# A change to a kernel

A Trainium2 kernel in Tile. Each change is traced through the code before it is run; then its result is given, and at the end why.

## The inputs

From the reference program:

~~~python
D_MODEL = 1024
BATCH = 1
SEQ = 1024
DEPTH = 2
DEC_BATCH = 8
DEC_SEQ = 8
PAST_LEN = 8192
PAGE_SIZE = 128
N_EVEN = (DEPTH + 1) // 2
N_ODD = DEPTH // 2
POOL_WINDOWS = (2, 4, 8, 16)
N_POOL_GROUPS = len(POOL_WINDOWS)
D_POOL = D_MODEL // 2
POOL_GROUP = D_POOL // N_POOL_GROUPS
POOL_BUF = max(POOL_WINDOWS) - 1
D_CONF = D_MODEL // 2
CONF_WIDTH = 31
D_GCONV = D_MODEL
GCONV_WIDTH = 3
D_FF = 2816
FFN_CONV_WIDTH = 3
N_MEM = 256
N_MEM_HEADS = 4
MEM_HEAD_DIM = D_MODEL // N_MEM_HEADS
RMS_EPS = 1e-6
LN_EPS = 1e-5
NORM_MIX_PRE, NORM_MIX_POST, NORM_X_PRE, NORM_X_POST, NORM_FFN_PRE, NORM_FFN_POST, NORM_MEM = range(7)
N_NORMS = 7
kernel_name = 'hybrid_pool_conformer_shortconv_decoder_step'
~~~

The reference program's inputs, by name, type and shape:

~~~text
x_prompt: float32 [1, 1024, 1024]
x_sample: float32 [8, 8, 1024]
state_pool: float32 [1, 8, 15, 512]
state_conf: float32 [1, 8, 30, 512]
state_gconv: float32 [1, 8, 2, 1024]
state_ffn: float32 [2, 8, 2, 2816]
cache_mem_k: float32 [2, 8, 256, 4, 256]
cache_mem_v: float32 [2, 8, 256, 4, 256]
mem_prompt: float32 [1, 256, 1024]
norm_gains: float32 [2, 7, 1024]
w_in_even: float32 [1, 1024, 1536]
w_pool: float32 [1, 4, 128, 128]
pool_scale: float32 [1, 512]
conf_w: float32 [1, 31, 512]
conf_b: float32 [1, 512]
conf_ln_g: float32 [1, 512]
conf_ln_b: float32 [1, 512]
w_out_even: float32 [1, 1024, 1024]
w_in_odd: float32 [1, 1024, 3072]
gconv_w: float32 [1, 3, 1024]
w_out_odd: float32 [1, 1024, 1024]
w_mem_q: float32 [2, 1024, 1024]
w_mem_k: float32 [2, 1024, 1024]
w_mem_v: float32 [2, 1024, 1024]
w_mem_o: float32 [2, 1024, 1024]
w_ffn_gate: float32 [2, 1024, 2816]
w_ffn_up: float32 [2, 1024, 2816]
ffn_conv_w: float32 [2, 3, 2816]
ffn_conv_b: float32 [2, 2816]
w_ffn_down: float32 [2, 2816, 1024]
~~~

## The kernel

This version passes the check below. Parts that the changes do not touch are left out, as marked.

~~~python
import concourse.bass as bass
import concourse.tile as tile
from concourse import mybir
F32 = mybir.dt.float32
F32R = mybir.dt.float32r
AF = mybir.ActivationFunctionType
ALU = mybir.AluOpType
AX = mybir.AxisListType
P = 128
D = 1024
KC = 8
NP = 512
NS = 64
N2 = NP + NS
HB = N2 // 2
NF = 22
WINDOWS = (2, 4, 8, 16)
PB = 15
CW = 31
NH = 4
DH = 256
NM = 256
NB = 8
ZS = NS
RMS_EPS = 1e-6
LN_EPS = 1e-5
MIX_PRE, MIX_POST, X_PRE, X_POST, FFN_PRE, FFN_POST, MEM = range(7)
CONST_COLS = {}
def _lay_consts():
    off = 0
    for name, n in (
        ("gain", 2 * 7 * 8), ("conf_w", 4 * CW), ("conf_b", 4), ("ln_g", 4), ("ln_b", 4),
        ("pool_scale", 4), ("gconv_w", 8 * 3), ("ffn_w", 2 * NF * 3), ("ffn_b", 2 * NF),
        ("corr", 4 * PB), ("ident", P),
    ):
        CONST_COLS[name] = (off, n)
        off += n
    return off
N_CONST = _lay_consts()
class Half:
    def __init__(self, i):
        self.i = i
        self.n = NP if i == 0 else N2
        if i == 0:
            self.banks = [(0, NP)]
        else:
            self.banks = [(0, HB), (HB, HB)]
        if i == 0:
            self.pieces = [(0, 0, NP, 0, "p")]
        else:
            self.pieces = [(0, 0, HB, 0, "p"), (1, 0, NP - HB, HB, "p"), (1, NP - HB, NS, NP, "s")]
def extent(ap):
    a = ap.ap
    n = 0
    for stride, size in a[1:] if ap.space != bass.MemoryType.DRAM else a:
        n += stride * (size - 1)
    return ap.offset, ap.offset + n + 1
class Times:
    FIXED = {"vector": 70, "scalar": 93, "gpsimd": 145}
    RATE = {"vector": 1.045, "scalar": 0.836, "gpsimd": 2.11}
    def __init__(self):
        self.free = {"tensor": 0.0, "vector": 0.0, "scalar": 0.0, "gpsimd": 0.0, "sync": 0.0, "dma": 0.0}
        self.written = {}
        self.last = {}
        self.floor = {}
        self.rings = {}
    def ready(self, ap):
        parts = self.written.get(ap.tensor.name)
        if not parts:
            return 0.0
        lo, hi = extent(ap)
        return max([t for l, h, t in parts if l < hi and lo < h], default=0.0)
    def tile(self, ap, ring, n):
        r = self.rings.setdefault(ring, [])
        if len(r) == n:
            self.floor[ap.tensor.name] = self.last.get(r.pop(0), 0.0)
        r.append(ap.tensor.name)
        return ap
    def note(self, ap, t):
        name = ap.tensor.name
        lo, hi = extent(ap)
        parts = self.written.setdefault(name, [])
        parts[:] = [p for p in parts if not (lo <= p[0] and p[1] <= hi)]
        parts.append((lo, hi, t))
        self.last[name] = max(self.last.get(name, 0.0), t)
    def run(self, engine, ns, outs, ins):
        t = self.free[engine]
        for a in ins:
            t = max(t, self.ready(a) + 60)
        for a in outs:
            t = max(t, self.ready(a), self.floor.get(a.tensor.name, 0.0))
        if engine == "sync":
            self.free["sync"] = t + 60
            t = self.free["dma"] = max(self.free["dma"], t + 1500) + ns
        else:
            t += ns
            self.free[engine] = t
        for a in ins:
            self.last[a.tensor.name] = max(self.last.get(a.tensor.name, 0.0), t)
        for a in outs:
            self.note(a, t)
class Engine:
    def __init__(self, tk, name):
        self.times, self.name = tk.times, name
        self.eng = getattr(tk.tc.nc, name)
    def cost(self, op, out, ins, kw):
        n = 1
        for d in out.shape[1:]:
            n *= d
        if op == "dma_start" and self.name != "sync":
            return 1100
        if self.name == "sync":
# ... lines 113 to 132 left out
    def __getattr__(self, op):
        f = getattr(self.eng, op)
        def call(*args, **kw):
            aps = [a for a in args if hasattr(a, "tensor")]
            outs = [kw["out"]] if "out" in kw else [aps.pop(0)]
            if "accum_out" in kw:
                outs.append(kw["accum_out"])
            ins = aps + [a for k, a in kw.items() if k not in ("out", "accum_out") and hasattr(a, "tensor")]
            r = f(*args, **kw)
            self.times.run(self.name, self.cost(op, outs[0], ins, kw), outs, ins)
            return r
        return call
class Core:
    def __init__(self, tk):
        for name in ("tensor", "vector", "scalar", "gpsimd", "sync"):
            setattr(self, name, Engine(tk, name))
class Slot:
    def __init__(self, tk, shape, dt, name):
        self.t = tk.S.tile(list(shape), dt, tag="s", name=name)
        self.name, self.live, self.freed, self.times = name, tk.live, tk.freed, tk.times
        self.live[name] = self.live.get(name, 0) + 1
        if self.freed and sum(self.live.values()) + len(self.freed) > NSLOT["s"]:
            self.times.floor[self.t.tensor.name] = self.freed.pop(0)
    def __del__(self):
        self.live[self.name] -= 1
        self.freed.append(self.times.last.get(self.t.tensor.name, 0.0))
    def __getitem__(self, i):
        return self.t[i]
class Chunks:
    def __init__(self, tk, n, name):
        self.tk, self.n, self.name = tk, n, name
        self.slots = [None] * 4
    def __getitem__(self, c):
        if self.slots[c // 2] is None:
            self.slots[c // 2] = self.tk.s([P, 2, self.n], F32, self.name)
        return self.slots[c // 2][:, c % 2, :]
    def pair(self, i):
        self[2 * i]
        return self.slots[i].t
    def all(self):
        for i in range(4):
            self.pair(i)
        return self
    def clear(self):
        self.slots = [None] * 4
class Ops:
    def __init__(self, tk, n, name):
        self.tk, self.n, self.name = tk, n, name
        self.slots = [None] * KC
    def __getitem__(self, c):
        if self.slots[c] is None:
            self.slots[c] = self.tk.s([P, 2, self.n], F32R, self.name)
        return self.slots[c].t
    def clear(self):
        self.slots = [None] * KC
class Thread:
    def __init__(self, name):
        self.name = name
        self.bg = []
        self.gen = None
        self.want = None
        self.phase = 0
        self.reserve = 0
        self.keep = 0
class Trunk:
    def __init__(self, tc, t, pools):
        self.tc, self.t = tc, t
        self.times = Times()
        self.live, self.freed = {}, []
        self.slow = []
        self.nc = Core(self)
        self.S, self.T, self.W, self.B, self.C, self.R = pools
        self.halves = [Half(0), Half(1)]
        self.order, self.raw, self.ready = [], [], []
        self.n_load = self.n_split = self.n_used = 0
    @property
    def now(self):
        return self.times.free["tensor"]
    def idle(self, ns):
        self.times.free["tensor"] += ns
    def slack(self, engine):
        while self.times.free[engine] - self.now > BACKLOG:
            yield "step"
    def after(self, *aps, margin=0):
        while self.now < max(self.times.ready(a) for a in aps) + margin:
            yield "step"
    def pipe(self, n, stages, cond=None, src=None):
        done = [0] * len(stages)
        times = [[0.0] * n for _ in stages]
        while done[-1] < n:
            some = False
            for i in reversed(range(len(stages))):
                c = done[i]
                if c >= n or (i and (done[i - 1] <= c or self.now < times[i - 1][c])):
                    continue
                if i + 1 < len(stages) and c - done[i + 1] >= 2:
                    continue
                engine, f = stages[i]
                if self.times.free[engine] - self.now > BACKLOG:
                    continue
                if i == 0 and (cond is not None and not cond() or src is not None and self.times.ready(src(c)) > self.now):
                    continue
                f(c)
                times[i][c] = self.times.free[engine] + 100
                done[i] += 1
                some = True
            yield None if some else "step"
    def s(self, shape, dt, name):
        if self.count() >= NSLOT["s"]:
            raise RuntimeError("slots: %s for %s" % ({k: n for k, n in self.live.items() if n}, name))
        return Slot(self, shape, dt, name)
    def count(self):
        return sum(self.live.values())
    def room(self, n):
        return self.count() + n + max(2, sum(th.reserve + th.keep for th in self.threads)) <= NSLOT["s"]
    def tt(self, n=608, name="t"):
        return self.times.tile(self.T.tile([P, n], F32, tag="t", name=name), "t", NSLOT["t"])
    def bank(self, shape=(P, 512), name="b"):
        return self.times.tile(self.B.tile(list(shape), F32, tag="b", name=name), "b", 8)
    def const(self, name, i, n=1):
        off = CONST_COLS[name][0]
        return self.cst[:, off + i:off + i + n]
    def gain(self, l, g, c):
        return self.const("gain", (l * 7 + g) * 8 + c)
    def load_to(self, i):
        while self.n_load < min(i, len(self.order)):
            w = self.times.tile(self.W.tile([P, 1024], F32, tag="w", name="wraw"), "w", NSLOT["w"])
            self.nc.sync.dma_start(w, self.t["w"][_INDEX[self.order[self.n_load]]])
            self.raw.append(w)
            self.n_load += 1
    def split_to(self, i):
        nc = self.nc
        while self.n_split < min(i, len(self.order)):
            self.load_to(self.n_split + 1)
            w = self.raw.pop(0)
            hi = self.times.tile(self.W.tile([P, 1024], F32R, tag="w", name="whi"), "w", NSLOT["w"])
            nc.scalar.activation(out=hi, in_=w, func=AF.Copy)
            lo = self.times.tile(self.W.tile([P, 1024], F32R, tag="w", name="wlo"), "w", NSLOT["w"])
            nc.vector.tensor_tensor(out=lo, in0=w, in1=hi.bitcast(F32), op=ALU.subtract)
            self.ready.append((hi, lo))
            self.n_split += 1
    def take(self, unit):
        assert self.order[self.n_used] == unit
        self.n_used += 1
        self.split_to(self.n_used - 1 + AHEAD[0])
        self.load_to(self.n_used - 1 + AHEAD[0] + AHEAD[1])
        return self.ready.pop(0)
    def background(self):
        some = False
        for slow in (False, True):
            for th, gen in [(x, g) for x in self.threads for g in x.bg if (g in self.slow) == slow]:
                while True:
                    try:
                        r = next(gen)
                    except StopIteration:
                        th.bg.remove(gen)
                        break
                    if r == "step":
                        break
                    some = True
        return some
    def can_run(self, th):
        w = th.want
        if w is None:
            return True
        if w == "bg":
            return not th.bg
        if w[0] == "wait":
            return w[1]()
        if w[0] == "slots":
            return self.count() + w[1] + sum(x.keep for x in self.threads) <= NSLOT["s"]
        raise ValueError(w)
    def schedule(self, script):
        idle = 0
        for th in script:
            phase = th.phase
            while th.phase == phase:
                if self.can_run(th):
                    th.want = next(th.gen)
# ... lines 312 to 320 left out
                else:
                    idle = 0 if self.background() else idle + 1
                    self.idle(100)
                    if idle > 2000:
                        raise RuntimeError(
                            "stuck: %s, %s" % ([(x.name, x.phase, x.want, len(x.bg)) for x in self.threads],
                                               {k: n for k, n in self.live.items() if n}))
    def mm3(self, out, w, x, start, stop):
        nc = self.nc
        nc.tensor.matmul(out, lhsT=w[0], rhs=x[0], start=start, stop=False)
        nc.tensor.matmul(out, lhsT=w[0], rhs=x[1], start=False, stop=False)
        nc.tensor.matmul(out, lhsT=w[1], rhs=x[0], start=False, stop=stop)
    @staticmethod
    def wk(w, k):
        return w[0][:, k * P:(k + 1) * P], w[1][:, k * P:(k + 1) * P]
    def proj(self, w, xs, H):
        out = []
        for o, n in H.banks:
            b = self.bank()
            for k in range(KC):
                x = xs[k]
                self.mm3(b[:, :n], self.wk(w, k), (x[:, 0, o:o + n], x[:, 1, o:o + n]), k == 0, k == KC - 1)
                if k in MID:
                    self.background()
            out.append(b)
        return out
    def split(self, dst, src):
        nc = self.nc
        nc.scalar.activation(out=dst[:, 0], in_=src, func=AF.Copy)
        nc.vector.tensor_tensor(out=dst[:, 1], in0=src, in1=dst[:, 0].bitcast(F32), op=ALU.subtract)
    def rstd_gen(self, acc, n, out, dim, eps):
        nc = self.nc
        offs = []
        o = 0
        while o < n:
            offs.append((o, min(P, n - o)))
            o += P
        nt = len(offs)
        yield from self.after(acc)
        ps = self.bank(name="psum_s")
        for j, (o, m) in enumerate(offs):
            o = o + m - P
            nc.tensor.matmul(ps[:, j:j + 1], lhsT=acc[:, o:o + P], rhs=self.ones[:, 0:1])
        v = self.R.tile([P, 8], F32, tag="v", name="v")
        nc.vector.tensor_scalar(out=v[:, :nt], in0=ps[:, :nt], scalar1=1.0 / dim, scalar2=eps,
                                op0=ALU.mult, op1=ALU.add)
        r = self.R.tile([P, 8], F32, tag="r", name="r")
        q = self.R.tile([P, 8], F32, tag="q", name="q")
        nc.gpsimd.tensor_tensor(out=r[:, :nt], in0=v[:, :nt], in1=self.mhalf[:, :nt], op=ALU.pow)
        nc.gpsimd.tensor_tensor(out=q[:, :nt], in0=v[:, :nt], in1=r[:, :nt], op=ALU.mult)
        nc.gpsimd.tensor_tensor(out=q[:, :nt], in0=q[:, :nt], in1=r[:, :nt], op=ALU.mult)
        nc.gpsimd.tensor_scalar(out=q[:, :nt], in0=q[:, :nt], scalar1=-0.5, scalar2=1.5, op0=ALU.mult, op1=ALU.add)
        nc.gpsimd.tensor_tensor(out=r[:, :nt], in0=r[:, :nt], in1=q[:, :nt], op=ALU.mult)
        yield from self.after(r)
        dg = self.tt(name="dg")
        nf = n // P
        nc.vector.tensor_tensor(
            out=dg[:, :nf * P].rearrange("p (j i) -> p j i", i=P),
            in0=self.ident.unsqueeze(1).to_broadcast([P, nf, P]),
            in1=r[:, :nf].unsqueeze(2).to_broadcast([P, nf, P]), op=ALU.mult)
        if nt > nf:
            o, m = offs[-1]
            nc.vector.tensor_scalar(out=dg[:, o:o + m], in0=self.ident[:, P - m:], scalar1=r[:, nf:nt],
                                    scalar2=None, op0=ALU.mult)
        yield from self.after(dg)
        for o in range(0, n, 512):
            m = min(512, n - o)
            pb = self.bank(name="psum_r")
            nc.tensor.matmul(pb[:, :m], lhsT=self.ones, rhs=dg[:, o:o + m])
            nc.scalar.activation(out=out[:, o:o + m], in_=pb[:, :m], func=AF.Copy)
        yield
    def square_add(self, acc, src, n, c):
        nc = self.nc
        if c == 0:
            nc.scalar.activation(out=acc, in_=src, func=AF.Square)
        else:
            sq = self.tt(name="sq")
            nc.scalar.activation(out=sq[:, :n], in_=src, func=AF.Square)
            nc.vector.tensor_tensor(out=acc, in0=acc, in1=sq[:, :n], op=ALU.add)
    def prenorm_gen(self, H, l, g, ops, x, acc=None):
# ... lines 401 to 406 left out
        hs = {}
        def gained(c):
            hs[c] = self.tt(name="h")[:, :n]
            nc.vector.scalar_tensor_tensor(out=hs[c], in0=x[c], scalar=self.gain(l, g, c), in1=r[:, :n],
                                           op0=ALU.mult, op1=ALU.mult)
            ops[c]
        def high(c):
            nc.scalar.activation(out=ops[c][:, 0], in_=hs[c], func=AF.Copy)
        def low(c):
            nc.vector.tensor_tensor(out=ops[c][:, 1], in0=hs.pop(c), in1=ops[c][:, 0].bitcast(F32), op=ALU.subtract)
        yield from self.pipe(KC, [("vector", gained), ("scalar", high), ("vector", low)], lambda: self.room(1))
    def squares(self, acc, x, n):
        nc = self.nc
        sq = {}
        def square(c):
            sq[c] = acc if c == 0 else self.tt(name="sq")[:, :n]
            nc.scalar.activation(out=sq[c], in_=x[c], func=AF.Square)
        def add(c):
            s = sq.pop(c)
            if c:
                nc.vector.tensor_tensor(out=acc, in0=acc, in1=s, op=ALU.add)
        return [("scalar", square), ("vector", add)]
    def postnorm_gen(self, H, l, g, x, y, acc, y_out=None):
        nc, n = self.nc, H.n
        r = self.tt(name="rs")
        yield from self.rstd_gen(acc[:, :n], n, r, D, RMS_EPS)
        hs = {}
        def gained(c):
            hs[c] = self.tt(name="h")[:, :n]
            nc.vector.scalar_tensor_tensor(out=hs[c], in0=y[c], scalar=self.gain(l, g, c), in1=r[:, :n],
                                           op0=ALU.mult, op1=ALU.mult)
        def add(c):
            e = nc.vector if self.times.free["vector"] < self.times.free["gpsimd"] else nc.gpsimd
            e.tensor_tensor(out=x[c], in0=x[c], in1=hs.pop(c), op=ALU.add)
            if y_out is not None and c % 2:
                nc.sync.dma_start(y_out[:, c - 1:c + 1, :], x.pair(c // 2))
# ... lines 443 to 449 left out
        return acc2
    def chain_gen(self, H, l, g, y, acc, l2, g2, ops, src, dst, y_out=None):
        x = Chunks(self, H.n, "x")
        while not self.room(4):
            yield "step"
        self.load_x(x, src)
        acc2 = yield from self.postnorm_gen(H, l, g, x, y, acc, y_out)
        if y_out is None:
            for i in range(4):
                self.nc.sync.dma_start(dst[:, 2 * i:2 * i + 2, :], x.pair(i))
            yield from self.prenorm_gen(H, l2, g2, ops, x, acc2)
        x.clear()
    def load_x(self, x, src):
        for i in range(4):
            self.nc.sync.dma_start(x.pair(i), src[:, 2 * i:2 * i + 2, :])
    def out_proj(self, th, H, name, ops, y, acc):
        nc = self.nc
        for c in range(KC):
            w = self.take((name, c))
            banks = self.proj(w, ops, H)
            yc = y[c]
            for b, (o, n) in zip(banks, H.banks):
                nc.scalar.activation(out=yc[:, o:o + n], in_=b[:, :n], func=AF.Copy)
            self.square_add(acc[:, :H.n], yc, H.n, c)
            yield "pe"
        ops.clear()
    def even_in(self, th, H, ops, cat):
# ... lines 477 to 479 left out
        ready = [0] * 4
        L = CW - 1
# ... lines 482 to 549 left out
    def pool_chunk(self, th, H, g, banks, pls):
# ... lines 551 to 559 left out
        else:
            nc.gpsimd.tensor_copy(out=a[:, 0:PB], in_=self.carry_a[:, g, :])
            as3 = self.times.tile(self.T.tile([P, 3, NB, PB + 8], F32, tag="t", name="as"), "t", NSLOT["t"])
            nc.sync.dma_start(as3[:, 0, :, 0:PB], self.t["st_pool"][:, g])
            parts.append((as3[:, 0], [as3[:, 1], as3[:, 2]]))
        for bi, bo, n, to, kind in H.pieces:
# ... lines 566 to 576 left out
        last = []
# ... lines 578 to 589 left out
        def finish():
            yield from self.after(last[-1][1])
            for out, src, e in last:
                nc.vector.scalar_tensor_tensor(out=out, in0=src, scalar=1.0 / w, in1=e, op0=ALU.mult,
                                               op1=ALU.subtract)
            yield from self.after(pd)
            nc.scalar.activation(out=pls[g][:, 0], in_=pd[:, :H.n], func=AF.Copy)
            yield from self.after(pls[g][:, 0])
            nc.vector.tensor_tensor(out=pls[g][:, 1], in0=pd[:, :H.n], in1=pls[g][:, 0].bitcast(F32),
                                    op=ALU.subtract)
        th.bg.append(finish())
    def conv_gen(self, H, us, cbs, ready, chunks, how):
        nc = self.nc
        for c in chunks:
# ... lines 604 to 632 left out
            ready[c] = 1
    def ln_gen(self, H, cbs, ready, cat):
        nc, n = self.nc, H.n
        cb = [cbs[c // 2][:, c % 2, :] for c in range(4)]
        order = (0, 2, 3, 1)
        acc = None
# ... lines 639 to 653 left out
        def centre(c):
            for b, (o, m) in zip(mus, H.banks):
                nc.vector.scalar_tensor_tensor(out=cb[c][:, o:o + m], in0=b[:, :m], scalar=-1.0 / 512,
                                               in1=cb[c][:, o:o + m], op0=ALU.mult, op1=ALU.add)
# ... lines 658 to 660 left out
        def scale(c):
            nc.vector.tensor_tensor(out=cb[c], in0=cb[c], in1=r[:, :n], op=ALU.mult)
        def silu(c):
            nc.scalar.activation(out=cb[c], in_=cb[c], func=AF.Silu, scale=self.const("ln_g", c),
                                 bias=self.const("ln_b", c))
            nc.scalar.activation(out=cat[4 + c][:, 0], in_=cb[c], func=AF.Copy)
        def low(c):
            nc.vector.tensor_tensor(out=cat[4 + c][:, 1], in0=cb[c], in1=cat[4 + c][:, 0].bitcast(F32),
                                    op=ALU.subtract)
        yield from self.pipe(4, [("vector", scale), ("scalar", silu), ("vector", low)], lambda: self.room(1))
        cbs.clear()
    def taps(self, ext, cv, n, ws, bias=None):
        nc = self.nc
        if bias is None:
            nc.scalar.activation(out=cv[:, :n], in_=ext[:, 0:n], func=AF.Copy, scale=ws[0])
        else:
            nc.scalar.activation(out=cv[:, :n], in_=ext[:, 0:n], func=AF.Identity, scale=ws[0], bias=bias)
        for j in (1, 2):
            nc.vector.scalar_tensor_tensor(out=cv[:, :n], in0=ext[:, j:j + n], scalar=ws[j], in1=cv[:, :n],
                                           op0=ALU.mult, op1=ALU.add)
    def ext_prefix(self, H, ext, carry, c, st):
        nc = self.nc
        if H.i == 0:
            nc.gpsimd.memset(ext[:, 0:2], 0.0)
        else:
            nc.gpsimd.tensor_copy(out=ext[:, 0:2], in_=carry[:, c, :])
            nc.gpsimd.tensor_copy(out=ext[:, 514:594].rearrange("p (b t) -> p b t", t=10)[:, :, 0:2],
                                  in_=st[:, c, :].rearrange("p (b t) -> p b t", t=2))
    def ext_states(self, H, ext, carry, c, outc):
        nc = self.nc
        if H.i == 0:
            nc.gpsimd.tensor_copy(out=carry[:, c, :], in_=ext[:, NP:NP + 2])
        else:
            nc.gpsimd.tensor_copy(out=outc[:, c, 0:2], in_=ext[:, NP:NP + 2])
            nc.gpsimd.tensor_copy(out=outc[:, c, 2:18].rearrange("p (b t) -> p b t", t=2),
                                  in_=ext[:, 514:594].rearrange("p (b t) -> p b t", t=10)[:, :, 8:])
    def ext_views(self, H, ext, sh):
        out = []
        for bi, bo, n, to, kind in H.pieces:
            if kind == "p":
                out.append((bi, slice(bo, bo + n), slice(to, to + n), ext[:, sh + to:sh + to + n], lambda a: a))
            else:
                v = ext[:, 514:594].rearrange("p (b t) -> p b t", t=10)[:, :, sh:sh + 8]
                out.append((bi, slice(bo, bo + n), slice(to, to + n), v,
                            lambda a: a.rearrange("p (b t) -> p b t", t=8)))
        return out
    def odd_in(self, th, H, ops, yv):
# ... lines 708 to 710 left out
        if H.i == 1:
            st = self.times.tile(self.T.tile([P, 8, 16], F32, tag="t", name="st_g"), "t", NSLOT["t"])
            nc.sync.dma_start(st, self.t["st_gconv"])
            outc = self.times.tile(self.T.tile([P, 8, 18], F32, tag="t", name="out_g"), "t", NSLOT["t"])
        for c in range(8):
# ... lines 716 to 730 left out
            self.taps(ext, cv, ne, [self.const("gconv_w", c * 3 + j) for j in range(3)])
            yield "pe"
            yield ("slots", 1)
            w = self.take(("in_odd", 8 + c))
            bb = self.proj(w, ops, H)
            z = self.tt(name="z")[:, :H.n]
            for bi, bs, ts, v, like in self.ext_views(H, cv, 0):
                nc.vector.tensor_tensor(out=like(z[:, ts]), in0=like(bb[bi][:, bs]), in1=v, op=ALU.mult)
            self.split(yv[c], z)
            yield "pe" if c else "phase"
        ops.clear()
        th.reserve = 0
        if H.i == 1:
            nc.gpsimd.dma_start(self.t["o_gconv"], outc)
    def kv_thread(self, th):
        nc = self.nc
        mem = [self.s([P, 4, NM], F32, "mem") for _ in range(2)]
        for i in range(2):
            nc.sync.dma_start(mem[i].t, self.t["mem"][:, 4 * i:4 * i + 4, :])
            self.load_to(i + 1)
        rm = self.tt(name="rm")[:, :NM]
        todo, made = [], []
        def chunk(c):
            return mem[c // 4][:, c % 4, :]
        def norm_gen():
            acc = self.tt(name="acc")[:, :NM]
            yield from self.pipe(KC, self.squares(acc, [chunk(c) for c in range(KC)], NM), src=chunk)
            yield from self.rstd_gen(acc, NM, rm, D, RMS_EPS)
        def op_gen(l, ops):
            def gained(c):
                h[c] = self.tt(name="h")[:, :NM]
                nc.vector.tensor_scalar(out=h[c], in0=chunk(c), scalar1=self.gain(l, MEM, c), scalar2=None,
                                        op0=ALU.mult)
            def high(c):
                nc.scalar.activation(out=ops[c][:, 0], in_=h[c], func=AF.Copy)
            def low(c):
                nc.vector.tensor_tensor(out=ops[c][:, 1], in0=h.pop(c), in1=ops[c][:, 0].bitcast(F32),
                                        op=ALU.subtract)
            h = {}
            yield from self.pipe(KC, [("vector", gained), ("scalar", high), ("vector", low)], src=chunk)
            made.append(l)
        def out_gen():
            for l in range(2):
                for kind in "kv":
                    for c in range(KC):
                        while not todo:
                            yield "step"
                        yield from self.after(rm, todo[0])
                        b = todo[0]
                        if c % 2 == 0:
                            kt = self.tt(name="kt")
                        nc.vector.tensor_tensor(out=kt[:, (c % 2) * NM:(c % 2 + 1) * NM], in0=b[:, :NM], in1=rm,
                                                op=ALU.mult)
                        todo.pop(0)
                        b = None
                        if c % 2:
                            v = kt[:, :2 * NM].rearrange("p (c n) -> p c n", n=NM)
                            yield from self.after(v)
                            if kind == "k":
                                nc.sync.dma_start(self.t["o_memk"][l][:, c - 1:c + 1, :], v)
                                nc.sync.dma_start(self.kd[l][:, c - 1:c + 1, :], v)
                            else:
                                self.turn_v(l, c // 2, v)
                        yield
        mops = {}
        for l in range(2):
            yield ("slots", 4)
            mop = [self.s([P, 2, 2, NM], F32R, "mop") for _ in range(4)]
            mops[l] = [mop[c // 2][:, c % 2] for c in range(KC)]
            th.bg.append(op_gen(l, mops[l]))
            if l == 0:
                self.split_to(1)
                th.bg += [norm_gen(), out_gen()]
                yield "phase"
            yield ("wait", lambda: l in made)
            if l == 1:
                mem.clear()
            for kind in "kv":
                for c in range(KC):
                    yield ("wait", lambda: len(todo) < 4)
                    w = self.take(("%s%d" % (kind, l), c))
                    b = self.bank()
                    for k in range(KC):
                        self.mm3(b[:, :NM], self.wk(w, k), (mops[l][k][:, 0], mops[l][k][:, 1]), k == 0, k == KC - 1)
                    todo.append(b)
                    b = None
                    yield "pe"
            del mop, mops[l]
            yield "phase"
    def turn_v(self, l, h, v):
        nc = self.nc
        b = self.bank((P, 2, DH))
        for c in range(2):
            for t_ in range(2):
                nc.tensor.transpose(b[:, t_, c * P:(c + 1) * P], v[:, c, t_ * P:(t_ + 1) * P], self.ident)
        vt = self.tt(name="vt")[:, :2 * DH].rearrange("p (t d) -> p t d", d=DH)
        nc.scalar.activation(out=vt, in_=b, func=AF.Copy)
        for dst in (self.t["o_memv"][l], self.vd[l]):
            nc.sync.dma_start(dst[:, :, h * DH:(h + 1) * DH].rearrange("t p d -> p t d"), vt)
    def load_head(self, l, h, values):
        nc = self.nc
        raw = self.tt(name="kvraw")[:, :2 * NM].rearrange("p (c n) -> p c n", n=NM)
        if values:
            nc.sync.dma_start(raw, self.vd[l][:, :, h * DH:(h + 1) * DH].rearrange("k p d -> p k d"))
        else:
            nc.sync.dma_start(raw, self.kd[l][:, 2 * h:2 * h + 2, :])
        yield from self.after(raw)
        o = self.s([P, 2, 2, NM], F32R, "kv")
        self.split(o, raw)
        yield from self.after(o.t)
        return o
    def softmax(self, bank, pr, nt, m=P):
        nc = self.nc
        sc = DH ** -0.5
        mx = self.R.tile([P, 4], F32, tag="mx", name="mx")[:m]
        nc.vector.tensor_reduce(out=mx[:, :nt], in_=bank, axis=AX.X, op=ALU.max, negate=True)
        nc.vector.tensor_scalar(out=mx[:, :nt], in0=mx[:, :nt], scalar1=sc, scalar2=None, op0=ALU.mult)
        sm = self.R.tile([P, 4], F32, tag="sm", name="sm")[:m]
# ... lines 849 to 852 left out
        for j in range(nt):
            nc.vector.tensor_scalar(out=pr[:, j, :], in0=pr[:, j, :], scalar1=sm[:, j:j + 1], scalar2=None,
                                    op0=ALU.mult)
    def free(self, n):
        while self.count() + n > NSLOT["s"]:
            yield "step"
# ... lines 859 to 915 left out
    def attention_gen(self, th, l, H, q, done, out):
# ... lines 917 to 935 left out
        th.keep = 0
        def high(c):
            nc.scalar.activation(out=out[c][:, 0], in_=q[c], func=AF.Copy)
        def low(c):
            nc.vector.tensor_tensor(out=out[c][:, 1], in0=q[c], in1=out[c][:, 0].bitcast(F32), op=ALU.subtract)
        yield from self.pipe(KC, [("scalar", high), ("vector", low)], lambda: self.room(1), src=lambda c: q[c])
    def attend(self, th, H, l, ops, out):
        nc = self.nc
        q, done = Chunks(self, H.n, "q"), [0]
        th.keep = KEEP
        th.bg.append(self.attention_gen(th, l, H, q, done, out))
        for h in range(NH):
            yield ("slots", 1)
            for dc in range(2):
                w = self.take(("q%d" % l, 2 * h + dc))
                banks = self.proj(w, ops, H)
                for b, (o, n) in zip(banks, H.banks):
                    nc.scalar.activation(out=q[2 * h + dc][:, o:o + n], in_=b[:, :n], func=AF.Copy)
                if dc == 0:
                    yield "pe"
            done[0] = h + 1
            if h == NH - 1:
                ops.clear()
            yield "phase"
        yield "bg"
    def ffn(self, th, H, l, ops, ys, acc):
        nc = self.nc
        ne = NP if H.i == 0 else 592
        st = outc = None
        if H.i == 1:
            st = self.times.tile(self.T.tile([P, NF, 16], F32, tag="t", name="st_f"), "t", NSLOT["t"])
            nc.sync.dma_start(st, self.t["st_ffn"][l])
            outc = self.times.tile(self.T.tile([P, NF, 18], F32, tag="t", name="out_f"), "t", NSLOT["t"])
        zs = {}
        def down(f0):
            z = [zs.pop(f0), zs.pop(f0 + 1)]
            for c in range(KC):
                if c % 4 == 0:
                    w = self.take(("down%d" % l, f0 + c // 4))
                for o, n in H.banks:
                    b = self.bank()
                    for i in range(2):
                        self.mm3(b[:, :n], self.wk(w, (c % 4) * 2 + i), (z[i][:, 0, o:o + n], z[i][:, 1, o:o + n]),
                                 i == 0, i == 1)
                    if f0 == 0:
                        nc.scalar.activation(out=ys[c][:, o:o + n], in_=b[:, :n], func=AF.Copy)
                    else:
                        nc.vector.tensor_tensor(out=ys[c][:, o:o + n], in0=ys[c][:, o:o + n], in1=b[:, :n],
                                                op=ALU.add)
                if f0 == NF - 2:
                    self.square_add(acc[:, :H.n], ys[c], H.n, c)
                if c == 3:
                    yield "pe"
            yield "pe"
        for f in range(NF):
            th.reserve = max(0, 4 - len(zs)) + (4 if f < 3 else 0)
            w = self.take(("gate%d" % l, f))
            bg_ = self.proj(w, ops, H)
# ... lines 994 to 1020 left out
        th.reserve = 0
# ... lines 1022 to 1025 left out
    def half_thread(self, th, H):
        def chunks(name):
            return Chunks(self, H.n, name)
        def ops(name):
            return Ops(self, H.n, name)
        xd = self.xd[H.i]
# ... lines 1032 to 1039 left out
        for l in range(2):
# ... lines 1041 to 1050 left out
            h = ops("h")
            th.bg.append(self.chain_gen(H, l, MIX_POST, y, acc, l, X_PRE, h,
                                        self.t["x%d" % H.i] if l == 0 else xd, xd))
            yield "phase"
            yield "bg"
            o = ops("o")
            yield from self.attend(th, H, l, h, o)
            yield ("slots", 4)
            y = chunks("y").all()
            acc = self.tt(name="acc")
            yield from self.out_proj(th, H, "o%d" % l, o, y, acc)
            h = ops("h")
            th.bg.append(self.chain_gen(H, l, X_POST, y, acc, l, FFN_PRE, h, xd, xd))
            yield "phase"
            yield "bg"
            y = chunks("y")
            acc = self.tt(name="acc")
            yield from self.ffn(th, H, l, h, y, acc)
            h = ops("h")
            if l == 0:
                th.bg.append(self.chain_gen(H, l, FFN_POST, y, acc, l + 1, MIX_PRE, h, xd, xd))
                yield "phase"
                yield "bg"
            else:
                th.bg.append(self.chain_gen(H, l, FFN_POST, y, acc, l, FFN_POST, h, xd, xd, self.t["y%d" % H.i]))
                yield "phase"
    def run(self):
        nc, t = self.nc, self.t
        C = self.C
        self.cst = C.tile([P, N_CONST], F32, name="cst")
        nc.scalar.dma_start(self.cst, t["consts"])
        self.ident = self.const("ident", 0, P)
        self.ones = C.tile([P, P], F32, name="ones")
        self.mhalf = C.tile([P, 8], F32, name="mhalf")
        nc.vector.memset(self.ones, 1.0)
        nc.vector.memset(self.mhalf, -0.5)
        self.zero = C.tile([P, 1], F32, name="zero")
        nc.vector.memset(self.zero, 0.0)
        self.carry_u = C.tile([P, 4, CW - 1], F32, name="carry_u")
        self.carry_a = C.tile([P, 4, PB], F32, name="carry_a")
        self.carry_g = C.tile([P, 8, 2], F32, name="carry_g")
        self.carry_f = C.tile([P, NF, 2], F32, name="carry_f")
        a, b, k = Thread("a"), Thread("b"), Thread("k")
        self.threads = [k, a, b]
        a.gen = self.half_thread(a, self.halves[0])
        b.gen = self.half_thread(b, self.halves[1])
        k.gen = self.kv_thread(k)
        by_name = {"a": a, "b": b, "k": k}
        todo = {n: phases(n) for n in by_name}
        script = []
        for word in SCRIPT.split():
            n, _, times = word.partition("*")
            for _ in range(int(times or 1)):
                self.order += todo[n].pop(0)
                script.append(by_name[n])
        assert not any(todo.values()), todo
        self.schedule(script)
        while any(th.bg for th in self.threads):
            self.background()
            self.idle(100)
SCRIPT = """
# ... lines 1112 to 1128 left out
def phases(thread):
    if thread == "k":
        return [[]] + [[("%s%d" % (n, l), c) for n in "kv" for c in range(8)] for l in range(2)]
    return [[]] + layer_units(0) + layer_units(1)
class Samples:
    def __init__(self, tk, l, o):
        self.tk, self.l, self.o = tk, l, o
        self.raw, self.parts, self.pr = {}, {}, {}
        self.order = [(kind, h, i) for h in range(NH) for kind in "kv" for i in range(4)]
    def blocks(self, name):
        tk = self.tk
        z = [tk.s([P, NB * (2 * ZS + 8)], F32R, name) for _ in range(2)]
        for t in z:
            tk.nc.gpsimd.tensor_copy(out=t.t, in_=tk.zero[:, 0:1].to_broadcast([P, NB * (2 * ZS + 8)]))
        return z
    @staticmethod
    def diagonal(z, part):
        return z.t.rearrange("p (b n) -> p b n", n=2 * ZS + 8)[:, :, part * ZS:part * ZS + 8]
    def fill(self, z, src):
        nc = self.tk.nc
        v = src.rearrange("p (b t) -> p b t", t=8)
        nc.vector.tensor_copy(out=self.diagonal(z, 0), in_=v)
        nc.vector.tensor_tensor(out=self.diagonal(z, 1), in0=v, in1=self.diagonal(z, 0).bitcast(F32),
                                op=ALU.subtract)
    def load(self, job):
        kind, h, i = job
        t = self.tk.s([P, 1024], F32, "cache")
        self.tk.nc.sync.dma_start(t.t, self.tk.t["cache_" + kind][self.l, h, i])
        self.raw[job] = t
    def cut(self, job):
        tk, nc = self.tk, self.tk.nc
        raw = self.raw.pop(job)
        hi, lo = (tk.s([P, 1024], F32R, "cache") for _ in range(2))
        nc.scalar.activation(out=hi.t, in_=raw.t, func=AF.Copy)
        nc.vector.tensor_tensor(out=lo.t, in0=raw.t, in1=hi.t.bitcast(F32), op=ALU.subtract)
        self.parts[job] = (hi, lo)
    def loader(self):
        tk = self.tk
        jobs, raw = list(self.order), []
        while jobs or raw:
# ... lines 1169 to 1177 left out
            else:
                yield "step"
    def product(self, kind, h, zs, banks):
        tk = self.tk
        for i in range(4):
# ... lines 1183 to 1199 left out
    def rows(self, b, out):
        nc = self.tk.nc
        lo = self.tk.tt(name="slo")[:NS, :256]
        nc.scalar.activation(out=lo, in_=b[NS:, :256], func=AF.Copy)
        nc.vector.tensor_tensor(out=out, in0=b[:NS, :256], in1=lo, op=ALU.add)
# ... lines 1205 to 1222 left out
    def outputs(self):
# ... lines 1224 to 1226 left out
        for h in range(NH):
# ... lines 1228 to 1236 left out
            yield
            banks = []
            yield from self.product("v", h, ptz, banks)
            so = tk.tt(name="so")
            self.rows(banks[0], so[:NS, :DH])
            yield from tk.after(so)
            for dc in range(2):
                b = tk.bank()
                nc.tensor.transpose(b[:, :NS], so[:NS, dc * P:(dc + 1) * P], tk.ident[:NS, :NS])
                nc.scalar.activation(out=self.o[2 * h + dc][:, NP:], in_=b[:, :NS], func=AF.Copy)
            del so
            yield
CUT_AHEAD = 2
AHEAD = (3, 2)
CACHE_AHEAD = 2
CACHE_ROOM = 6
KEEP = 4
BACKLOG = 2500
MID = (3,)
def _units():
    u = [("in_even", c) for c in range(12)] + [("out_even", c) for c in range(8)]
    u += [("in_odd", c) for c in range(24)] + [("out_odd", c) for c in range(8)]
    for l in range(2):
        u += [("%s%d" % (n, l), c) for n in "qokv" for c in range(8)]
        u += [("%s%d" % (n, l), c) for n in ("gate", "up", "down") for c in range(NF)]
    return u
_INDEX = {u: i for i, u in enumerate(_units())}
N_UNITS = len(_INDEX)
IN_SHAPES = {
    "w": (N_UNITS, P, 1024), "wpool": (P, 4, P), "consts": (P, N_CONST),
    "x0": (P, KC, NP), "x1": (P, KC, N2), "mem": (P, KC, NM),
    "st_conf": (P, 4, NB, CW - 1), "st_pool": (P, 4, NB, PB), "st_gconv": (P, 8, 16), "st_ffn": (2, P, NF, 16),
    "cache_k": (2, NH, 4, P, 1024), "cache_v": (2, NH, 4, P, 1024),
}
OUT_SHAPES = {
    "y0": (P, KC, NP), "y1": (P, KC, N2),
    "o_pool_p": (P, 4, PB), "o_pool_s": (P, 4, NB, PB), "o_conf_p": (P, 4, CW - 1), "o_conf_s": (P, 4, NB, CW - 1),
    "o_gconv": (P, 8, 18), "o_ffn": (2, P, NF, 18), "o_memk": (2, P, KC, NM), "o_memv": (2, 2, P, D),
}
def build(tc, t):
    from contextlib import ExitStack
    with ExitStack() as ctx:
        C = ctx.enter_context(tc.tile_pool(name="c", bufs=1))
        R = ctx.enter_context(tc.tile_pool(name="r", bufs=2))
        S = ctx.enter_context(tc.tile_pool(name="s", bufs=NSLOT["s"]))
        T = ctx.enter_context(tc.tile_pool(name="t", bufs=NSLOT["t"]))
        W = ctx.enter_context(tc.tile_pool(name="w", bufs=NSLOT["w"]))
        B = ctx.enter_context(tc.tile_pool(name="b", bufs=8, space=bass.MemoryType.PSUM))
        DR = ctx.enter_context(tc.tile_pool(name="d", bufs=1, space=bass.MemoryType.DRAM))
        with tc.manual_schedule():
            k = Trunk(tc, t, (S, T, W, B, C, R))
            k.kd = [DR.tile([P, KC, NM], F32, name="kd%d" % l) for l in range(2)]
            k.vd = [DR.tile([2, P, D], F32, name="vd%d" % l) for l in range(2)]
            k.xd = [DR.tile([P, KC, h.n], F32, name="xd%d" % h.i) for h in k.halves]
            k.run()
NSLOT = {"s": 30, "t": 12, "w": 10}
def lay_out(inp):
    import numpy as np
    i = {k: np.asarray(v) for k, v in inp.items()}
    def units(w):
        m = w.shape[1] // P
        return w.reshape(8, P, m, P).transpose(2, 1, 0, 3).reshape(m, P, 1024)
    def pairs(w):
        return w.reshape(NF // 2, 2, P, 2, 4, P).transpose(0, 3, 2, 4, 1, 5).reshape(NF, P, 1024)
    src = {"in_even": units(i["w_in_even"][0]), "out_even": units(i["w_out_even"][0]),
           "in_odd": units(i["w_in_odd"][0]), "out_odd": units(i["w_out_odd"][0])}
    for l in range(2):
        src["q%d" % l] = units(i["w_mem_q"][l])
        src["o%d" % l] = units(i["w_mem_o"][l])
        src["k%d" % l] = units(i["w_mem_k"][l])
        src["v%d" % l] = units(i["w_mem_v"][l])
        src["gate%d" % l] = units(i["w_ffn_gate"][l])
        src["up%d" % l] = units(i["w_ffn_up"][l])
        src["down%d" % l] = pairs(i["w_ffn_down"][l])
    w = np.stack([src[n][c] for n, c in _INDEX])
    def cm(a):
        n, d = a.shape
        return a.T.reshape(d // P, P, n).transpose(1, 0, 2)
    xp = cm(i["x_prompt"][0])
    xs = cm(i["x_sample"].reshape(NS, D))
    d = {"w": w, "wpool": i["w_pool"][0].transpose(1, 0, 2)}
    d["x0"] = xp[:, :, :NP]
    d["x1"] = np.concatenate([xp[:, :, NP:], xs], axis=2)
    d["mem"] = cm(i["mem_prompt"][0])
    def st(a):
        b, n, ch = a.shape
        return a.transpose(2, 0, 1).reshape(ch // P, P, b, n).transpose(1, 0, 2, 3)
    d["st_conf"] = st(i["state_conf"][0])
    d["st_pool"] = st(i["state_pool"][0])
    d["st_gconv"] = st(i["state_gconv"][0]).reshape(P, 8, 16)
    d["st_ffn"] = np.stack([st(i["state_ffn"][l]).reshape(P, NF, 16) for l in range(2)])
    k = i["cache_mem_k"].reshape(2, 4, 2, NM, NH, 2, P)
    d["cache_k"] = k.transpose(0, 4, 1, 6, 2, 5, 3).reshape(2, NH, 4, P, 1024)
    v = i["cache_mem_v"].reshape(2, 4, 2, 2, P, NH, DH)
    d["cache_v"] = v.transpose(0, 5, 1, 4, 2, 3, 6).reshape(2, NH, 4, P, 1024)
    def ch(a):
        c = a.shape[-1] // P
        return np.moveaxis(a.reshape(a.shape[:-1] + (c, P)), -1, 0)
    corr = np.zeros((P, 4, PB), np.float32)
    for g, wd in enumerate(WINDOWS):
        corr[:, g, :] = wd / np.minimum(np.arange(PB) + 1, wd)
    parts = {
        "gain": ch(i["norm_gains"]),
        "conf_w": ch(i["conf_w"][0]).transpose(0, 2, 1),
        "conf_b": ch(i["conf_b"][0]), "ln_g": ch(i["conf_ln_g"][0]), "ln_b": ch(i["conf_ln_b"][0]),
        "pool_scale": ch(i["pool_scale"][0]),
        "gconv_w": ch(i["gconv_w"][0]).transpose(0, 2, 1),
        "ffn_w": ch(i["ffn_conv_w"]).transpose(0, 1, 3, 2),
        "ffn_b": ch(i["ffn_conv_b"]),
        "corr": corr, "ident": np.eye(P, dtype=np.float32),
    }
    d["consts"] = np.concatenate([parts[n].reshape(P, -1) for n in CONST_COLS], axis=1)
    return {n: np.ascontiguousarray(d[n]) for n in IN_SHAPES}
def lay_back(r):
    import numpy as np
    def tm(a):
        return a.transpose(2, 1, 0).reshape(a.shape[2], -1)
# ... lines 1354 to 1356 left out
    def sp(a):
        return tm(a)[None]
    def ss(a):
        return a.transpose(2, 3, 1, 0).reshape(a.shape[2], a.shape[3], -1)
# ... lines 1361 to 1371 left out
def kernel(**inputs):
# ... lines 1373 to 1377 left out
    for n, s in IN_SHAPES.items():
        assert arrays[n].shape == tuple(s), (n, arrays[n].shape, s)
        t[n] = nc.dram_tensor(n, s, mybir.dt.from_np(arrays[n].dtype), kind="ExternalInput").ap()
    for n, s in OUT_SHAPES.items():
        t[n] = nc.dram_tensor(n, s, F32, kind="ExternalOutput").ap()
# ... lines 1383 to 1387 left out
~~~

## The check

Each version is built for the chip and then run in the instruction-level simulator with its race detector on. The run must end, and the outputs must be finite and agree with the reference within bounds. A version can fail by a data race, a semaphore race, a deadlock, NaN or inf, wrong values, a read of memory that it has not written, or a refusal by the build. The simulator fills memory that was never written with NaN and refuses most reads of bytes that still belong to an earlier tile. Tile gives a tile its slot at its first write; tiles of one tag take their slots in the order in which the code first writes them, while other ready work may be reordered; a deadlock over slots is found when the kernel is built. The race detector takes semaphore waits and drains, with what follows from them, as order. Queue order serves between TensorE's matmuls and transposes, except in the row-tile case below; on another engine it does not order a compute instruction's write after an earlier compute instruction's read, whatever the distance. It also counts as data races, when nothing orders them, two engines on one PSUM bank and 32-partition quadrant, reads included; two matmuls from different row tiles of one tiling mode into one bank and quadrant; and two Pool instructions in which different Q7 cores both read or both write the same 16 partitions, the cores being counted from each operand's start partition. A wait on an engine's compute instruction covers its earlier compute instructions. Most reads of SBUF or PSUM bytes last written under another tensor's name are refused, padding included.

## Change 1, to the kernel above

~~~diff
--- before.py
+++ after.py
@@ -213,8 +213,8 @@
     def slack(self, engine):
         while self.times.free[engine] - self.now > BACKLOG:
             yield "step"
-    def after(self, *aps, margin=0):
-        while self.now < max(self.times.ready(a) for a in aps) + margin:
+    def after(self, *aps):
+        while self.now < max(self.times.ready(a) for a in aps) + MARGIN:
             yield "step"
     def pipe(self, n, stages, cond=None, src=None):
         done = [0] * len(stages)
@@ -245,7 +245,7 @@
         return sum(self.live.values())
     def room(self, n):
         return self.count() + n + max(2, sum(th.reserve + th.keep for th in self.threads)) <= NSLOT["s"]
-    def tt(self, n=608, name="t"):
+    def tt(self, n=594, name="t"):
         return self.times.tile(self.T.tile([P, n], F32, tag="t", name=name), "t", NSLOT["t"])
     def bank(self, shape=(P, 512), name="b"):
         return self.times.tile(self.B.tile(list(shape), F32, tag="b", name=name), "b", 8)
@@ -274,7 +274,7 @@
     def take(self, unit):
         assert self.order[self.n_used] == unit
         self.n_used += 1
-        self.split_to(self.n_used - 1 + AHEAD[0])
+        self.split_to(self.n_used - 1 + MUST)
         self.load_to(self.n_used - 1 + AHEAD[0] + AHEAD[1])
         return self.ready.pop(0)
     def background(self):
@@ -290,6 +290,11 @@
                     if r == "step":
                         break
                     some = True
+        free = self.times.free
+        while (self.raw and self.n_split < self.n_used + AHEAD[0] and self.times.ready(self.raw[0]) <= self.now
+               and max(free["vector"], free["scalar"]) - self.now <= SPLIT_BACKLOG):
+            self.split_to(self.n_split + 1)
+            some = True
         return some
     def can_run(self, th):
         w = th.want
@@ -748,7 +753,7 @@
         for i in range(2):
             nc.sync.dma_start(mem[i].t, self.t["mem"][:, 4 * i:4 * i + 4, :])
             self.load_to(i + 1)
-        rm = self.tt(name="rm")[:, :NM]
+        rm = self.C.tile([P, NM], F32, name="rm")
         todo, made = [], []
         def chunk(c):
             return mem[c // 4][:, c % 4, :]
@@ -799,7 +804,6 @@
             mops[l] = [mop[c // 2][:, c % 2] for c in range(KC)]
             th.bg.append(op_gen(l, mops[l]))
             if l == 0:
-                self.split_to(1)
                 th.bg += [norm_gen(), out_gen()]
                 yield "phase"
             yield ("wait", lambda: l in made)
@@ -958,7 +962,7 @@
                 ops.clear()
             yield "phase"
         yield "bg"
-    def ffn(self, th, H, l, ops, ys, acc):
+    def ffn(self, th, H, l, ops, ys, acc, last=None):
         nc = self.nc
         ne = NP if H.i == 0 else 592
         st = outc = None
@@ -969,6 +973,21 @@
         zs = {}
         def down(f0):
             z = [zs.pop(f0), zs.pop(f0 + 1)]
+            if f0 == NF - 2 and last is not None:
+                ws = [self.take(("down%d" % l, f0 + i)) for i in range(2)]
+                for o, n in H.banks:
+                    for c in range(KC):
+                        b = self.bank()
+                        for i in range(2):
+                            self.mm3(b[:, :n], self.wk(ws[c // 4], (c % 4) * 2 + i),
+                                     (z[i][:, 0, o:o + n], z[i][:, 1, o:o + n]), i == 0, i == 1)
+                        yc = ys[c][:, o:o + n]
+                        nc.vector.tensor_tensor(out=yc, in0=yc, in1=b[:, :n], op=ALU.add)
+                        self.square_add(acc[:, o:o + n], yc, n, c)
+                        if c % 4 == 3:
+                            yield "pe"
+                    th.bg.append(last(o, n))
+                return
             for c in range(KC):
                 if c % 4 == 0:
                     w = self.take(("down%d" % l, f0 + c // 4))
@@ -1065,15 +1084,39 @@
             yield "bg"
             y = chunks("y")
             acc = self.tt(name="acc")
-            yield from self.ffn(th, H, l, h, y, acc)
-            h = ops("h")
-            if l == 0:
-                th.bg.append(self.chain_gen(H, l, FFN_POST, y, acc, l + 1, MIX_PRE, h, xd, xd))
+            if l == 0 or H.i == 0:
+                yield from self.ffn(th, H, l, h, y, acc)
+                h = ops("h")
+                th.bg.append(self.chain_gen(H, l, FFN_POST, y, acc, l + 1, MIX_PRE, h, xd, xd,
+                                            None if l == 0 else self.t["y%d" % H.i]))
                 yield "phase"
-                yield "bg"
+                if l == 0:
+                    yield "bg"
             else:
-                th.bg.append(self.chain_gen(H, l, FFN_POST, y, acc, l, FFN_POST, h, xd, xd, self.t["y%d" % H.i]))
+                x = chunks("x")
+                def last(o, n):
+                    return self.last_gen(H, y, acc, x, o, n, self.t["y%d" % H.i])
+                yield from self.ffn(th, H, l, h, y, acc, last)
                 yield "phase"
+    def last_gen(self, H, y, acc, x, o, n, y_out):
+        nc = self.nc
+        if x.slots[0] is None:
+            x.all()
+            self.load_x(x, self.xd[H.i])
+        r = self.tt(name="rs")
+        yield from self.rstd_gen(acc[:, o:o + n], n, r, D, RMS_EPS)
+        hs = {}
+        def gained(c):
+            hs[c] = self.tt(name="h")[:, :n]
+            nc.vector.scalar_tensor_tensor(out=hs[c], in0=y[c][:, o:o + n], scalar=self.gain(1, FFN_POST, c),
+                                           in1=r[:, :n], op0=ALU.mult, op1=ALU.mult)
+        def add(c):
+            e = nc.vector if c % 2 else nc.gpsimd
+            xc = x[c][:, o:o + n]
+            e.tensor_tensor(out=xc, in0=xc, in1=hs.pop(c), op=ALU.add)
+            if c % 2:
+                nc.sync.dma_start(y_out[:, c - 1:c + 1, o:o + n], x.pair(c // 2)[:, :, o:o + n])
+        yield from self.pipe(KC, [("vector", gained), ("vector", add)])
     def run(self):
         nc, t = self.nc, self.t
         C = self.C
@@ -1251,6 +1294,9 @@
 CACHE_AHEAD = 2
 CACHE_ROOM = 6
 KEEP = 4
+SPLIT_BACKLOG = 1500
+MUST = 2
+MARGIN = 1000
 BACKLOG = 2500
 MID = (3,)
 def _units():
@@ -1289,7 +1335,7 @@
             k.vd = [DR.tile([2, P, D], F32, name="vd%d" % l) for l in range(2)]
             k.xd = [DR.tile([P, KC, h.n], F32, name="xd%d" % h.i) for h in k.halves]
             k.run()
-NSLOT = {"s": 30, "t": 12, "w": 10}
+NSLOT = {"s": 30, "t": 11, "w": 10}
 def lay_out(inp):
     import numpy as np
     i = {k: np.asarray(v) for k, v in inp.items()}
~~~

### Trace

1. The hunks, in order.
- `after`: the margin becomes `MARGIN` = 1000; it shifts the trace order.
- `tt`: default width 608 to 594; tag "t".
- `take`: splits to `n_used - 1 + MUST`; tag "w".
- `background`: adds opportunistic `split_to`; tag "w".
- `rm`: moves from tag "t" to pool C, [P, 256] fp32.
- `kv_thread`: drops `split_to(1)`.
- `ffn`/`down`: new `last` branch; two weight units, PSUM tag "b", column slices of `ys` and `acc`.
- `half_thread`: half 1, layer 1 uses `last_gen`.
- `last_gen`: `rstd_gen` on `acc[:, o:o + n]`, tiles `rs` and `h`, slots `x`, DMA to `y1`.
- Constants; `NSLOT["t"]` 12 to 11.

2. Does 594 still hold every "t" use? The widest printed view is `ext[:, 514:594]`. `taps` reads `ext[:, j:j + n]` with j = 2, `ne` = 592, ending at 594. N2 = 576 fits. `as3` is 3·8·23 = 552 elements, `out_f` 22·18 = 396. The allocations in `even_in` and `conv_gen` are left out. For SBUF, the pool falls from at least 12·2432 = 29184 bytes to about 11·2376 plus padding if those shrink too, and `rm` adds 1024 bytes. One slot is removed, which outweighs `rm`.

3. Is `rm` written before it is read? `rstd_gen(acc, NM, rm, ...)` writes `out[:, 0:256]` through the ScalarE copy from `psum_r`. `out_gen` reads it after `self.after(rm, todo[0])`. For an unwritten tensor `ready` returns 0.0, so the trace order depends on `norm_gen` finishing before `todo[0]` is ready. That takes 24 matmuls after `made` holds l, plus the new 1000 margin. In `background`, `norm_gen` is advanced before `out_gen`. This order is probable but rests on the cost model, which is partly left out. The name "rm" is new in pool C and has only that writer.

4. Does `take` always find a split unit? On the first call `n_used` = 1, so after `split_to(2)` units 0 and 1 are split and `ready.pop(0)` yields unit 0. The removed `split_to(1)` carried no wait, since Tile derives them. In general `n_split` ≥ `n_used` + 1 or the end of `order`. In `background`, `self.raw` non-empty means `n_load` > `n_split`, so the split pops a loaded tile. The loop stops at `n_split` = `n_used` + 3.

5. Slots of tag "w" (10). Right after `take` with `n_used` = u, loads reach u + 4. If `background` splits to u + 3 while unit u−1 is still in use (the `MID` call inside `proj`), the live tiles are unit u−1 (2), units u..u+2 (6), one raw, and during the last split its raw source: 10. In the old code `take` split to u + 2 after the earlier unit's matmuls were all written. Now a `whi` or `wlo` can be written in mid-projection, and it needs a free slot whose release does not wait on a later instruction of the same engine. The matmuls of unit u−1 depend on no later split, so ten slots suffice on this count, with nothing spare. In the `last` branch both units are taken before any matmul: 4 tiles, and these are the final units if the script ends there; `SCRIPT` is left out. A slot deadlock is possible, not shown.

6. Slots of tag "t" (11). `rm` leaving removes one long-lived tile, matching the lost slot. `last_gen` holds `acc`, and per generator `rs` and `dg` or up to two `h` tiles, with two generators at most, plus `sq` and `out_f`. That nears 11 but `h` tiles release after `add`, and no cycle appears in the printed lines.

7. The new `down` branch. Half 1 has `banks = [(0, 288), (288, 288)]`. For o = 0, c = 0..7: weights `ws[c // 4]`, block `(c % 4) * 2 + i`, the same mapping as the old loop. `mm3` has start at i = 0 and stop at i = 1, one fresh bank each, n = 288 ≤ 512. `ys[c]` was written at f0 = 0. The add has one PSUM input on VectorE, which is legal. `square_add(acc[:, 0:288], yc, 288, 0)` writes `acc` columns 0..287 with Square; c = 1..7 add into the same columns. Then `th.bg.append(last(0, 288))`. Columns 288..575 of `acc` are first written in the o = 288 pass. This `acc` is a fresh `self.tt(name="acc")`, and the old `square_add` at `f0 == NF - 2` is skipped by the `return`.

8. `rstd_gen` with n = 288. The loop gives `offs` = (0,128), (128,128), (256,32), nt = 3. The matmul loop shifts `o = o + m - P`: 0, 128, 160. So `lhsT` is `acc[:, 0:128]`, `[128:256]`, `[160:288]`, all inside the slice just written. For the second bank these are columns 288..575 of the tile, written by then. No unwritten column is read. Column j = 2 of `ps` holds on partition p the sum for token 160 + p.

9. Building `dg`. nf = 288 // 128 = 2, so `dg[:, :256]` gets two diagonals. The tail uses `offs[-1]` = (256, 32): `dg[:, 256:288] = ident[:, 96:] * r[:, 2:3]`. Column i is non-zero at partition 96 + i, whose value belongs to token 160 + 96 + i = 256 + i. That matches. One matmul with m = 288 and one copy fill `r[:, 0:288]`, exactly what `gained` reads as `r[:, :n]`. The R-pool tags `v`, `r`, `q` have two buffers, and at most two such generators of this thread overlap, with `r` released after `dg`.

10. `x` in `last_gen`. The first generator finds `x.slots[0] is None`, takes four slots and loads all of `xd[1]`, last written by the X_POST `chain_gen` before `yield "bg"`. The second generator sees the slots filled. There is no `room(4)` check: `s` raises at 30 live. At that point `ops` (8, if not yet cleared), `y` (4) and `z` (2) give 14, plus 4 is 18, plus thread a's tail `x` and `y` (8) is 26. The end of `ffn` is left out; the count stays under 30.

11. `add` and the store. For c = 0 GpSimd adds `h` into `x[0][:, o:o+n]`, both SBUF fp32, legal. For c = 1 VectorE adds, then the DMA reads `x.pair(0)[:, :, o:o+288]` into `y_out[:, 0:2, o:o+288]`. The last trip, c = 7, writes chunks 6..7. `pipe` runs `add(c)` in order after `gained(c)`. The two banks cover columns 0..575 of `y1` disjointly, and Tile orders the DMA after both writers. GpSimd operands start at partition 0 and its neighbours are GpSimd ops on other tiles or dependent ones with Tile's waits. The gain `self.gain(1, FFN_POST, c)` equals the old one for l = 1.

12. Half 0, layer 1. `chain_gen` now gets `l + 1, MIX_PRE`, but with `y_out` set the `prenorm_gen` branch is skipped, so gain index 2 is never read. The number of "phase" yields per thread is unchanged. The final loop in `run` drains both `last_gen` generators.

13. Weighing. No certain fault was found. The possible ones are a slot deadlock on "w" or "t" from the changed trace order (steps 5, 6) and the trace order of `rm` (step 3). The riskiest new access is the `lhsT` read of the half-written `acc`, closed by `o = o + m - P`, which keeps the third window at 160..287. The version is expected to pass.

Verdict before the run: it passes the check (chance of passing: 66 in 100).

### Result

The version read memory that it had not written, or went out of bounds.

~~~text
RuntimeError: Attempt to read data for sbuf tensor rm_103 (id: 18) accessed memory that's uninitialized
~~~

## Trying a fix

Step 3 of the trace found this fault and judged the good order probable. `rm_103` in the message is its pool-C tile `rm`: with `MARGIN` = 1000, `rstd_gen` passes three waits on `acc`, `r` and `dg` before its copy into `rm`, `out_gen` only one after its bank. A repair must order `out_gen` behind `norm_gen` explicitly, whatever the modelled times.

~~~diff
--- before.py
+++ after.py
@@ -755,5 +755,5 @@
             self.load_to(i + 1)
         rm = self.C.tile([P, NM], F32, name="rm")
-        todo, made = [], []
+        todo, made, normed = [], [], []
         def chunk(c):
             return mem[c // 4][:, c % 4, :]
@@ -762,4 +762,5 @@
             yield from self.pipe(KC, self.squares(acc, [chunk(c) for c in range(KC)], NM), src=chunk)
             yield from self.rstd_gen(acc, NM, rm, D, RMS_EPS)
+            normed.append(True)
         def op_gen(l, ops):
             def gained(c):
@@ -779,5 +780,5 @@
                 for kind in "kv":
                     for c in range(KC):
-                        while not todo:
+                        while not todo or not normed:
                             yield "step"
                         yield from self.after(rm, todo[0])
~~~

`normed` is filled only after `rstd_gen` has written all 256 columns of `rm`, so every multiply in `out_gen` is traced behind that write. While it waits, `todo` holds at most four of eight PSUM banks and the `len(todo) < 4` wait leaves room for `psum_s` and `psum_r`. The later trace order shifts, so a slot deadlock on tag "w" or "t", or a second early read hidden so far, remains possible. Passing is the likelier outcome. Chance of passing: 77 in 100.

The patched version passed the check.

The run confirms the cause: with `normed` in place the read is traced after the write, and nothing was shown by a run on a chip. This cures the fault and keeps every part of the change. Thread k can hold at most four waiting banks until `norm_gen` ends. `ready` still returns 0.0 for an unwritten tensor, and the DRAM reads of `self.kd` and `self.vd` in `load_head` have no guard inside that function.

## Why change 1 failed

The rule is Tile's: it derives dependencies from the order in which accesses are traced, so a read traced before a tile's first write waits for nothing. `ready` has `if not parts: return 0.0`, so the old guard waited on the PSUM bank alone. Before the change only the modelled timing kept the write first. A chip would be harmed too: the multiply would scale `o_memk` and `kd` by stale SBUF bytes.

The trace in hindsight. Step 3 found the hole and then closed it on "24 matmuls after `made` holds l, plus the new 1000 margin". The 24 is right (8 × 3), but the margin was credited to the reader only, while the waits in the printed `rstd_gen` were left out of the count.

"`norm_gen` is advanced before `out_gen`" gives no order, because `background` leaves a generator at its first "step" and moves to the next. The exact modelled times depend on `cost` and `schedule`, which are partly left out, but the direction in which `MARGIN` shifts the order was visible: three added margins before the write of `rm`, one before the read. No run isolated `MARGIN`; `MUST`, the dropped `split_to(1)` and the split in `background` also move the modelled times, so its share in the early read is inferred. Step 13 should have ranked this first.

The slot deadlock suspected in steps 5 and 6 did not occur: the failing version built, and the patched version passes with `MUST`, the split in `background`, `MARGIN` and `NSLOT` as the change set them.

To carry over. When a change alters delays in a trace-time scheduler whose readiness test treats an unwritten tile as ready, count the added delay on the writer's path and on the reader's path for each tile shared between generators. A guard that cannot block before the first write does not order the read.
